# A change to a kernel

A Trainium2 kernel in raw Bass. Each change is traced through the code before it is run; then its result is given, and at the end why.

## The inputs

From the reference program:

~~~python
D_MODEL = 1024
BATCH = 1
SEQ = 1024
DEPTH = 1
CHUNK = 64
EPS = 1e-6
A_HEADS = 8
A_HEAD_DIM = 64
A_WIDTH = A_HEADS * A_HEAD_DIM
A_PAST_CHUNKS = 8
A_BAND = A_PAST_CHUNKS + 1
A_MAX_REL = 128
B_HEADS = 4
B_HEAD_DIM = 128
B_WIDTH = B_HEADS * B_HEAD_DIM
CONV_K = 4
FFN_HIDDEN = ((8 * D_MODEL + 3 * 256 - 1) // (3 * 256)) * 256
N_MOD = 6
IN_SIZES = (A_WIDTH, A_WIDTH, A_WIDTH, 3 * B_WIDTH, B_WIDTH, B_HEADS, B_HEADS, D_MODEL, D_MODEL)
IN_DIM = sum(IN_SIZES)
IN_SPLITS = tuple(int(s) for s in np.cumsum(IN_SIZES)[:-1])
kernel_name = "hybrid_chunk_attn_gated_deltanet_adaln"
_drawn_inputs = setup_inputs
def setup_inputs(seed: int = 0) -> dict:
    key = jax.random.key(seed)
    ks = jax.random.split(key, 18)
    f32 = jnp.float32
    def nrm(k, shape, scale):
        return jax.random.normal(k, shape, f32) * scale
    x = nrm(ks[0], (BATCH, SEQ, D_MODEL), 1.0)
    c = nrm(ks[1], (BATCH, D_MODEL), 1.0)
    w_ada = nrm(ks[2], (DEPTH, D_MODEL, N_MOD * D_MODEL), 0.5 * D_MODEL ** -0.5)
    b_ada = nrm(ks[3], (DEPTH, N_MOD * D_MODEL), 0.02)
    norm1_g = 1.0 + nrm(ks[4], (DEPTH, D_MODEL), 0.02)
    norm2_g = 1.0 + nrm(ks[5], (DEPTH, D_MODEL), 0.02)
    w_in = nrm(ks[6], (DEPTH, D_MODEL, IN_DIM), D_MODEL ** -0.5)
    rel_table = nrm(ks[7], (DEPTH, A_HEADS, 2 * A_MAX_REL + 1), 0.2)
    w_conv = nrm(ks[8], (DEPTH, CONV_K, 3 * B_WIDTH), CONV_K ** -0.5)
    a_log = jnp.log(jax.random.uniform(ks[9], (DEPTH, B_HEADS), f32, 1.0, 16.0))
    dt = jnp.exp(jax.random.uniform(ks[10], (DEPTH, B_HEADS), f32, math.log(1e-3), math.log(1e-1)))
    dt_bias = dt + jnp.log(-jnp.expm1(-dt))
    gdn_norm_g = 1.0 + nrm(ks[11], (DEPTH, B_HEAD_DIM), 0.02)
    w_branch_a = nrm(ks[12], (DEPTH, A_WIDTH, D_MODEL), A_WIDTH ** -0.5)
    w_branch_b = nrm(ks[13], (DEPTH, B_WIDTH, D_MODEL), B_WIDTH ** -0.5)
    w_out = nrm(ks[14], (DEPTH, D_MODEL, D_MODEL), D_MODEL ** -0.5)
    w_ffn_in = nrm(ks[15], (DEPTH, D_MODEL, 2 * FFN_HIDDEN), D_MODEL ** -0.5)
    w_ffn_out = nrm(ks[16], (DEPTH, FFN_HIDDEN, D_MODEL), FFN_HIDDEN ** -0.5)
    final_g = 1.0 + nrm(ks[17], (D_MODEL,), 0.02)
    return {"x": x, "c": c, "w_ada": w_ada, "b_ada": b_ada, "norm1_g": norm1_g,
            "norm2_g": norm2_g, "w_in": w_in, "rel_table": rel_table, "w_conv": w_conv,
            "a_log": a_log, "dt_bias": dt_bias, "gdn_norm_g": gdn_norm_g,
            "w_branch_a": w_branch_a, "w_branch_b": w_branch_b, "w_out": w_out,
            "w_ffn_in": w_ffn_in, "w_ffn_out": w_ffn_out, "final_g": final_g}
def setup_inputs(seed=0):
    import zlib
    import numpy as np
    out = dict(_drawn_inputs(seed))
    spreads = {}
    factors = {'b_ada': 3.085,
     'norm1_g': 8.0,
     'norm2_g': 8.0,
     'rel_table': 8.0,
     'a_log': 3.767,
     'gdn_norm_g': 8.0,
     'final_g': 2.881}
    for name, (base, spread) in spreads.items():
        noise = np.random.default_rng([zlib.crc32(name.encode()), seed]).standard_normal(out[name].shape)
        drawn = base * np.exp(spread * noise) if base else spread * noise
        out[name] = jnp.asarray(drawn.astype(out[name].dtype))
    for name, factor in factors.items():
        out[name] = (out[name] * factor).astype(out[name].dtype)
    return out
~~~

## The kernel

This version passes the check below. Parts that the changes do not touch are left out, as marked.

~~~python
from contextlib import ExitStack
import concourse.bass as bass
from concourse import mybir
F32 = mybir.dt.float32
F32R = mybir.dt.float32r
I32 = mybir.dt.int32
ALU = mybir.AluOpType
ACT = mybir.ActivationFunctionType
AX_X = mybir.AxisListType.X
P = 128
S = 1024
D = 1024
KT = D // P
NT = S // P
HALF = S // 2
EPS = 1e-6
# ... lines 17 to 36 left out
SH1, SC1, GT1, SH2, SC2, GT2 = (8 * n for n in range(6))
# ... lines 38 to 42 left out
    def __init__(self, eng, sem, base=0):
        self.eng, self.sem, self.base, self.n = eng, sem, base, 0
    def link(self, ins):
        ins.then_inc(self.sem, 1)
        self.n += 1
        self.eng.wait_ge(self.sem, self.base + self.n)
def bc(ap, n):
    return ap.unsqueeze(2).broadcast_to([ap.shape[0], ap.shape[1], n])
def bc_mid(ap, n):
    return ap.unsqueeze(1).broadcast_to([ap.shape[0], n, ap.shape[1]])
def heads(ap):
    return ap.rearrange("p (h c) -> p h c", h=B_H)
def rsqrt(ch, eng, v, y, t):
    ch.link(eng.tensor_scalar(t.bitcast(I32), v.bitcast(I32), 1, None, ALU.arith_shift_right))
    ch.link(eng.tensor_scalar(y.bitcast(I32), t.bitcast(I32), -1.0, RSQRT_MAGIC, ALU.mult, ALU.add))
    for _ in range(3):
        ch.link(eng.tensor_tensor(t, y, y, ALU.mult))
        ch.link(eng.scalar_tensor_tensor(t, t, -0.5, v, ALU.mult, ALU.mult))
        ch.link(eng.scalar_tensor_tensor(y, t, 1.5, y, ALU.add, ALU.mult))
RSQRT_LINKS = 11
def hybrid_layer(nc, x, c, w_ada, b_ada, norm1_g, norm2_g, w_in, rel_rev, w_conv, a_log, dt_bias,
                 gdn_norm_g, w_branch_a, w_branch_b, w_out, w_ffn_in, w_ffn_out, final_g, out):
    with ExitStack() as ctx:
# ... lines 66 to 71 left out
        def sem(name):
            return ctx.enter_context(nc.semaphore(name))
# ... lines 74 to 87 left out
        act_hi = sb("act_hi", [P, KT, S], F32R)
        act_lo = sb("act_lo", [P, KT, S], F32R)
        w_raw = sb("w_raw", [P, NR, KT, P])
        w_hi = sb("w_hi", [P, 2, KT, P], F32R)
        w_lo = sb("w_lo", [P, 2, KT, P], F32R)
        est = sb("est", [P, 2, S])
        tmp = sb("tmp", [P, S])
        ident = sb("ident", [P, P])
        ones = sb("ones", [P, P])
        incl = sb("incl", [P, P])
        after = sb("after", [P, P])
# ... lines 99 to 101 left out
        modT = sb("modT", [P, 48])
        gs = sb("gs", [P, KT])
        gs2 = sb("gs2", [P, KT])
        gt1h = sb("gt1h", [P, KT])
# ... lines 106 to 108 left out
        ss = sb("ss", [P, NT])
        rr = sb("rr", [P, NT])
        rt = sb("rt", [P, NT])
# ... lines 112 to 132 left out
        dg0 = tmp[:, :].rearrange("p (t q) -> p t q", t=NT)
        with ExitStack() as st1:
# ... lines 135 to 164 left out
            bias = sbin(st1, "bias", [P, 2, 2 * P])
# ... lines 166 to 174 left out
            a_raw = sbin(st1, "a_raw", [P, 2, KT, P])
# ... lines 176 to 180 left out
        with ExitStack() as st3:
            xT = sbin(st3, "xT", [P, KT, S])
# ... lines 183 to 187 left out
        with ExitStack() as st4:
            sbin(st4, "xT_kept", [P, KT, S])
            frow = sbin(st4, "frow", [P, NT, D])
            gbc = sbin(st4, "gbc", [P, D])
        with ExitStack() as pst:
            ps = [psin(pst, f"ps{n}", [P, S]) for n in range(2)]
            aS = psin(pst, "aS", [P, S])
            aT = psin(pst, "aT", [P, HALF])
            gps = psin(pst, "gps", [P, HALF])
        with ExitStack() as pst2:
            pm = [psin(pst2, f"pm{n}", [P, S]) for n in range(4)]
# ... lines 199 to 208 left out
        xn_ready, hi_ready, lo_ready = sem("xn_ready"), sem("hi_ready"), sem("lo_ready")
        raw_in = [sem(f"raw_in{n}") for n in range(NR)]
        wa_in = sem("wa_in")
        whi_ready, wlo_ready, dense_mm = sem("whi_ready"), sem("wlo_ready"), sem("dense_mm")
# ... lines 213 to 238 left out
            "at_mm", "at_read", "pv_mm", "pv_read", "ya_stored"))
        ya_free, yb_free = sem("ya_free"), sem("yb_free")
        y_in = [sem(f"y_in{n}") for n in range(4)]
        z_in = [sem("z_in0"), sem("z_in1")]
        yz_ready, yhi_ready, ylo_ready = sem("yz_ready"), sem("yhi_ready"), sem("ylo_ready")
# ... lines 244 to 249 stand in the diff
        gth_ready, gu_read, hhi_ready, hlo_ready = sem("gth_ready"), sem("gu_read"), sem("hhi_ready"), sem("hlo_ready")
        gbc_in, ft_mm, ss_read = sem("gbc_in"), sem("ft_mm"), sem("ss_read")
        row_ready, out_stored = sem("row_ready"), sem("out_stored")
        D_CONV, D_A, D_B, D_M, D_O, D_F = 5, 13, 29, 45, 53, 61
        def raw_count(ds, i=0):
# ... lines 255 to 264 left out
        Q_AT = {s: q for q, s in enumerate(GSLOT)}
# ... lines 266 to 280 left out
            return t[:, h * P:(h + 1) * P]
        def ext_skew(h):
            v = ext_d[bass.ds(h, 1), P - 1:P - 1 + P * (EXT - 1)]
            return v.rearrange("a (p n) -> (a p) n", n=EXT - 1)[:, 0:2 * P]
        def diagonal(t, d):
# ... lines 286 to 291 stand in the diff
            def load_unit(ds, i, view, col):
                if ds >= NR:
                    sp.wait_ge(wlo_ready, ds - NR + 1 + 4 * i)
                sp.dma_start(w_raw[:, ds % NR], view[:, :, bass.ds(col, P)]).then_inc(raw_in[ds % NR], 16)
            for row, v in ((V_C, c), (V_ADA, b_ada), (V_N1, norm1_g), (V_N2, norm2_g), (V_NG, gdn_norm_g)):
# ... lines 297 to 305 left out
            def load_ada(n):
                if n >= 2:
                    sp.wait_ge(mod_mm, n - 1)
                for e, col in enumerate((SH1 * P, SC1 * P)):
                    sp.dma_start(adab[:, n % 2, :, e * 256:(e + 1) * 256],
                                 w_ada_v[:, :, col + n * 256:col + (n + 1) * 256]).then_inc(ada_in[n % 2], 16)
# ... lines 312 to 331 left out
            def store_conv(d):
                sp.wait_ge(est_ready, d)
                sp.dma_start(qkvb_d[group(d) * P:(group(d) + 1) * P, :], est[:, d % 2, :])\
# ... lines 335 to 343 left out
            for d in range(2, D_A):
# ... lines 345 to 351 left out
                if d == 8:
                    sp.wait_ge(xT_stored, 16)
                    sp.wait_ge(lo_ready, KT)
# ... lines 355 to 385 left out
            def next_gst(t):
                after_step(t, Q_TV)
                load_gst(t + 1, slice(0, 8), gst_in)
# ... lines 389 to 468 left out
            def projection_b(i, last):
# ... lines 470 to 476 left out
                for e in range(2):
                    sp.dma_start(bias[:, e, :], ext_skew(i * 2 + e)).then_inc(bias_in, 16)
# ... lines 479 to 489 left out
            def load_merge_unit(ds, i):
                sp.wait_ge(wlo_ready, ds - NR + 1 + 4 * i)
# ... lines 492 to 495 left out
            def load_y(k):
                src = ya_d[k * P:(k + 1) * P, :] if k < 4 else yb_d[(k - 4) * P:(k - 3) * P, P:P + S]
                sp.dma_start(yst[:, (k + 1) % 4, :], src).then_inc(y_in[k % 4], 16)
# ... lines 499 to 528 left out
            sp.wait_ge(dense_mm, D_O)
            sp.wait_ge(pair_free, 10)
            sp.dma_start(xT[:, :, :], xT_d.rearrange("(k p) t -> p k t", p=P)).then_inc(xT_in, 16)
# ... lines 532 to 555 left out
            sp.dma_start(gbc[:, :], bass.AP(final_g.tensor, 0, [[0, P], [1, D]])).then_inc(gbc_in, 16)
# ... lines 557 to 561 left out
        def _(pool):
# ... lines 563 to 565 left out
            pool.memset(ident[:, :], 0.0).then_inc(pool_chain, 1)
            pool.memset(ones[:, :], 1.0).then_inc(pool_chain, 1)
# ... lines 568 to 593 left out
            pool.tensor_scalar(ext[:, P - 1:EXT], rrow[:, :], rrow[:, 0:1], 1.0 / SCALE,
                               ALU.subtract, ALU.mult).then_inc(ext_ready, 1)
# ... lines 596 to 599 left out
            def store(ds, i, dst):
# ... lines 601 to 604 left out
                pool.dma_start(dst, est[:, ds % 2, :]).then_inc(est_stored[ds % 2], 16)
# ... lines 606 to 628 left out
            pool.wait_ge(lo_ready, KT)
# ... lines 630 to 664 left out
            def gdn_slot(t, s):
# ... lines 666 to 676 left out
                if q == Q_TV:
# ... lines 678 to 681 left out
                    pool.tensor_tensor(Xm[:, :], Xm[:, :], vn[:, :], ALU.add).then_inc(xm_ready, 1)
# ... lines 683 to 710 left out
        def _(pe):
            for s in (adam_mm, ast_free[0], ast_free[1], gdn_mm, o_mm):
                pe.sem_inc(s, LEAD)
            def dense_k(ds, k, dst, hi, lo, first, last):
                for n, (wt, at) in enumerate(((w_hi, hi), (w_hi, lo), (w_lo, hi))):
                    for h in range(2):
                        cols = slice(h * HALF, (h + 1) * HALF)
                        ins = pe.matmul(dst[:, cols], wt[:, ds % 2, k, :], at[:, cols],
                                        start=(first and n == 0), stop=(last and n == 2))
                return ins
            def unit_k(ds, i, k, dst):
                if k == 0:
                    pe.wait_ge(wlo_ready, ds + 1 + 4 * i)
# ... lines 724 to 728 left out
                if k == KT - 1:
                    ins.then_inc(dense_mm, 1)
            def in_step(k0, k1):
                steps = [(d, k) for k in range(k0, min(k1, 6)) for d in range(2)]
                return steps + [(d, k) for d in range(2) for k in range(max(k0, 6), k1)]
            def units01(n):
                for d, k in in_step(2 * n, 2 * n + 2):
                    if d == 0:
                        pe.wait_ge(lo_ready, k + 1)
                    ins = dense_k(d, k, ps[d], act_hi[:, k, :], act_lo[:, k, :], k == 0, k == 7)
                    if k == 7:
                        ins.then_inc(dense_mm, 1)
# ... lines 741 to 743 left out
            pe.transpose(gps[:, 0:n], vrow[:, :], ident[0:n, 0:n]).then_inc(vecT_mm, 1)
# ... lines 745 to 758 left out
            pe.wait_ge(wlo_ready, 2)
            for n in range(4):
# ... lines 761 to 765 left out
                for q in range(4):
                    col = 8 * (q // 2) + 2 * n + q % 2
# ... lines 768 to 874 left out
            with pe.Fori(0, 4) as i:
                for s in range(32):
# ... lines 877 to 879 left out
                    if s % 4 == 3:
                        a = s // 4
                        pe.wait_ge(asc_ready, i * ADA_PER + a + 3)
                        pe.matmul(aS[:, bass.ds(i * ADA_PER + a, 1)], asc[:, a % 2, :], ones[:, 0:1],
                                  start=True, stop=True).then_inc(adam_mm, 1)
            def attention_slot(i, s):
                for m in range(16):
                    e, qt = divmod(m, NT)
                    nk_ = min(BAND, qt + 1)
                    rows = slice(e * A_D, (e + 1) * A_D)
# ... lines 890 to 895 left out
                    if s == SC_AT[m + 1]:
# ... lines 897 to 901 left out
                        for kt in range(nk_):
                            dst = aT[:, kt * P:(kt + 1) * P] if kt < 4 else fifth(s)
                            ins = pe.transpose(dst, Pm[:, kt * P:(kt + 1) * P], ident[:, :])
# ... lines 905 to 921 left out
                for e in range(2):
                    if s == VT_AT[e]:
# ... lines 924 to 930 left out
                        rows = slice(e * A_D, (e + 1) * A_D)
                        for kt in range(NT):
                            ins = pe.transpose(aT[:, kt * A_D:(kt + 1) * A_D], ast[rows, 2, kt * P:(kt + 1) * P],
                                               ident[rows, rows])
# ... lines 935 to 944 left out
            def merge_k(b, k):
                ins = dense_k(D_M + b, k, pm[2 * (b % 2) + k // 4], y_hi[:, k, :], y_lo[:, k, :],
                              k % 4 == 0, k % 4 == 3)
                if k == 7:
                    ins.then_inc(dense_mm, 1)
            pe.wait_ge(wlo_ready, D_M + 2)
            for b, k in in_step(0, 8):
                pe.wait_ge(ylo_ready, k + 1)
                merge_k(b, k)
            for b in range(2, 8):
                d = D_M + b
                pe.wait_ge(wlo_ready, d + 1)
# ... lines 957 to 963 stand in the diff
                    pe.wait_ge(pair_free, 9)
                if b >= 4:
                    pe.wait_ge(x2_ready, b - 3)
                for k in range(8):
                    if b == 0:
# ... lines 969 to 990 stand in the diff
                    pe.wait_ge(wlo_ready, ds + 1 + 8 * i)
                    if e == 0 and n > 1:
                        pe.wait_ge(gu_read, n + 4 * i if read is None else read)
                    for k in range(KT):
                        ins = dense_k(ds, k, pm[e + (2 if n == 1 else 0)], act_hi[:, k, :], act_lo[:, k, :],
                                      k == 0, k == 7)
                    ins.then_inc(dense_mm, 1)
            def ffn_out(p, i, bs):
                for b in bs:
# ... lines 1000 to 1003 left out
                    dst = pm[2 + b % 2]
                    for e in range(2):
                        for n, (wt, at) in enumerate(((o_hi, h_hi), (o_hi, h_lo), (o_lo, h_hi))):
                            for h in range(2):
                                cols = slice(h * HALF, (h + 1) * HALF)
                                ins = pe.matmul(dst[:, cols], wt[:, e, b * P:(b + 1) * P], at[:, p % 2, e, cols],
                                                start=(e == 0 and n == 0), stop=(e == 1 and n == 2))
                    ins.then_inc(o_mm, 1)
            def ffn_body(n, i, read=None):
                gate_up(2 * n, i, read)
# ... lines 1014 to 1025 stand in the diff
                ffn_body(2, it)
                ffn_body(3, it)
            ffn_body(10, 0)
            ffn_out(10, 0, range(8))
            token_sums(1)
            for t in range(NT):
                if t >= 4:
                    pe.wait_ge(row_ready, t - 3)
# ... lines 1034 to 1040 stand in the diff
        @block.scalar
        def _(act):
            for s in (gdn_read, exp_ready, pv_read, at_read):
                act.sem_inc(s, LEAD)
            def split_hi(ds, i=0):
                act.wait_ge(raw_in[ds % NR], raw_count(ds, i))
                if ds >= 2:
                    act.wait_ge(dense_mm, ds - 1 + 4 * i)
                act.activation(w_hi[:, ds % 2], w_raw[:, ds % NR], ACT.Copy).then_inc(whi_ready, 1)
# ... lines 1050 to 1055 left out
            for t in range(NT):
# ... lines 1057 to 1059 left out
                act.activation(tmp[:, :], xr[:, t % 4, :], ACT.Square, accum_out=ss[:, t:t + 1])\
# ... lines 1061 to 1070 left out
            split_hi(0)
            split_hi(1)
            for n in range(4):
                if n < 3:
                    ada_rows(n + 1)
                for k in (2 * n, 2 * n + 1):
                    act.wait_ge(xn_ready, k + 1)
                    act.activation(act_hi[:, k, :], est[:, k % 2, :], ACT.Identity,
                                   bias=modT[:, SH1 + k:SH1 + k + 1]).then_inc(hi_ready, 1)
# ... lines 1080 to 1089 left out
            def pre_squares(t):
# ... lines 1091 to 1094 left out
                for h in range(B_H):
                    act.activation(hd(junk, h), hd(pk[:, e, 0], h), ACT.Square, accum_out=ssq[:, 0, t, h:h + 1])\
                        .then_inc(ssk_ready, 1)
            def query_squares(t):
# ... lines 1099 to 1104 left out
                for h in range(B_H):
                    ins = act.activation(hd(junk, h), hd((gps, aT)[e], h), ACT.Square,
                                         accum_out=ssq[:, 1, t, h:h + 1])
                ins.then_inc(pre_read[e], 1)
            def evac_conv(ds, i, col, beside=lambda: None):
                act.wait_ge(dense_mm, ds + 1 + 4 * i)
# ... lines 1111 to 1116 left out
                act.activation(est[:, ds % 2, :], ps[ds % 2][:, :], ACT.Copy, scale=col).then_inc(tap_ready, 1)
                split_hi(ds + 2, i)
                beside()
                act.wait_ge(taps_ready, ds + 4 * i)
                act.activation(tmp[:, :], est[:, ds % 2, :], ACT.Tanh).then_inc(th_ready, 1)
            for d in range(D_CONV):
                if d == 0:
                    split_hi(2)
                    act.wait_ge(lo_ready, KT)
                    act.activation(est[0:8, 0, :], ps[0][0:8, :], ACT.Copy).then_inc(ab_read, 1)
# ... lines 1127 to 1134 left out
            act.activation(eg[:, :, :, :].rearrange("p a t h -> p (a t h)"), aS[:, HALF:HALF + 96], ACT.Exp)\
                .then_inc(eg_ready, 1)
            act.wait_ge(lo_ready, KT)
            act.wait_ge(xT_stored, 16)
            for d in range(D_CONV, D_A):
                def beside():
# ... lines 1141 to 1147 left out
                    else:
                        for k in range(KT):
# ... lines 1150 to 1156 left out
            def gdn_read_act(t, q, order=None):
                dst = {Q_TV: vn, Q_T0: Tm, Q_Y5: Tm, Q_Z: zt, Q_W: Tm}.get(q)
                if dst is not None:
                    act.wait_ge(gdn_mm, t * NQ + q + 1 + LEAD)
                    act.activation(dst[:, :], gps[:, :], ACT.Copy).then_inc(gdn_read, 1)
# ... lines 1162 to 1165 left out
                if q == Q_KY:
                    act.wait_ge(gdn_read, t * NQ + Q_AY + 1 + LEAD)
                    for h in range(B_H):
                        act.activation(hd(junk, h), hd(om, h), ACT.Square, accum_out=sso[:, h:h + 1])\
                            .then_inc(sso_ready, 1)
            def evac(ds, i, kind):
                act.wait_ge(dense_mm, ds + 1 + 4 * i)
                act.wait_ge(est_ready, ds - 1 + 4 * i)
                if kind == "z":
                    act.activation(tmp[:, :], ps[ds % 2][:, :], ACT.Tanh, scale=0.5).then_inc(th_ready, 1)
                else:
                    act.wait_ge(conv_stored[ds % 2], 32)
                    act.wait_ge(est_stored[ds % 2], 16 * ((ds - 1) // 2 - 2) + 32 * i)
                    if kind == "copy":
                        act.activation(est[:, ds % 2, :], ps[ds % 2][:, :], ACT.Copy).then_inc(est_ready, 1)
                    else:
                        act.activation(est[:, ds % 2, :], ps[ds % 2][:, :], ACT.Tanh, scale=0.5)\
                            .then_inc(est_ready, 1)
                split_hi(ds + 2, i)
# ... lines 1185 to 1212 left out
            def exp_act(i, s):
                for m in range(16):
                    if s == SC_AT[m]:
                        w = min(BAND, m % NT + 1) * P
                        act.wait_ge(negm_ready, i * 16 + m + 1)
                        act.activation(Pm[:, 0:w], aS[:, 0:w], ACT.Exp, scale=SCALE, bias=negm[:, m % 2:m % 2 + 1],
# ... lines 1219 to 1224 left out
                    exp_act(i, s)
                    if s % 8 == 0 and s:
                        evac(D_B + s // 8 - 1, i, "tanh")
                attention_act(i, 32)
                evac(D_B + 3, i, "tanh")
# ... lines 1230 to 1236 stand in the diff
                act.wait_ge(y_in[k % 4], 16 * (k // 4 + 1))
                if k >= 4:
                    act.wait_ge(yz_ready, k - 3)
                act.activation(y_hi[:, k, :], yst[:, (k + 1) % 4, :], ACT.Copy).then_inc(yhi_ready, 1)
            for b in range(8):
# ... lines 1242 to 1255 stand in the diff
                if ahead:
                    split_hi(ds + 2, 2 * i)
                act.wait_ge(gu_read, n + 4 * i)
                act.activation(est[:, 0, :], pm[2 if n == 1 else 0][:, :], ACT.Tanh, scale=0.5)\
                    .then_inc(gth_ready, 1)
                if ahead:
                    split_hi(ds + 3, 2 * i)
                act.wait_ge(gu_read, n + 1 + 4 * i)
                act.activation(h_hi[:, (n // 2) % 2, n % 2, :], est[:, 1, :], ACT.Copy).then_inc(hhi_ready, 1)
# ... lines 1265 to 1285 left out
        def _(dve):
# ... lines 1287 to 1289 left out
            def split_lo(ds, i=0):
                dve.wait_ge(whi_ready, ds + 1 + 4 * i)
                dve.tensor_tensor(w_lo[:, ds % 2], w_raw[:, ds % NR], w_hi[:, ds % 2].bitcast(F32), ALU.subtract)\
                    .then_inc(wlo_ready, 1)
            dve.wait_ge(act_chain, 1)
            ch.link(dve.scalar_tensor_tensor(cs[:, :], cth[:, :], 1.0, vT[:, V_C:V_C + 8], ALU.add, ALU.mult))
# ... lines 1296 to 1298 left out
            def evac_x(t):
                dve.wait_ge(xt_mm, t + 1)
                dve.tensor_copy(xT0[:, :, t * P:(t + 1) * P], ps[t % 2][:, :].rearrange("p (k q) -> p k q", k=KT))\
                    .then_inc(xt_read, 1)
            def ada_sum(n):
                dve.wait_ge(ada_in[n % 2], 32 * (n // 2 + 1))
                dst = asum[:, n % 2, :]
                ch.link(dve.tensor_scalar(dst, adab[:, n % 2, 0, :], cs[:, 0:1], None, ALU.mult))
                for k in range(1, 5):
                    ins = dve.scalar_tensor_tensor(dst, adab[:, n % 2, k, :], cs[:, k:k + 1], dst,
                                                   ALU.mult, ALU.add)
# ... lines 1310 to 1315 left out
            ch.link(dve.tensor_scalar(ss[:, :], ss[:, :], 1.0 / D, EPS, ALU.mult, ALU.add))
            rsqrt(ch, dve, ss[:, :], rr[:, :], rt[:, :])
            dve.wait_ge(consts_ready, 3)
            dve.tensor_tensor(dg0, bc_mid(ident[:, :], NT), bc(rr[:, :], P), ALU.mult).then_inc(diag_ready, 1)
            dve.wait_ge(xt_read, NT)
            ada_sum(0)
            split_lo(0)
            split_lo(1)
            def norm_scale(k, x_t, gain, rb, n0):
                if k >= 2:
                    dve.wait_ge(lo_ready, n0 + k - 1)
                dve.scalar_tensor_tensor(est[:, k % 2, :], x_t, gain, rb, ALU.mult, ALU.mult).then_inc(xn_ready, 1)
            def norm_lo(k, sh, n0):
                dve.wait_ge(hi_ready, n0 + k + 1)
                dve.scalar_tensor_tensor(act_lo[:, k, :], est[:, k % 2, :], modT[:, sh + k:sh + k + 1],
                                         act_hi[:, k, :].bitcast(F32), ALU.add, ALU.subtract).then_inc(lo_ready, 1)
            def both(v):
                return v.rearrange("p (a k) -> p a k", a=2)
            for n in range(4):
# ... lines 1335 to 1337 left out
                two = slice(2 * n, 2 * n + 2)
                dve.tensor_tensor(both(modT[:, 0:16])[:, :, two], both(gps[:, 0:16])[:, :, two],
                                  both(vT[:, V_ADA:V_ADA + 16])[:, :, two], ALU.add).then_inc(mod_ready, 1)
                dve.wait_ge(mod_ready, n + 1)
                ch.link(dve.scalar_tensor_tensor(gs[:, two], modT[:, SC1 + 2 * n:SC1 + 2 * n + 2], 1.0,
                                                 vT[:, V_N1 + 2 * n:V_N1 + 2 * n + 2], ALU.add, ALU.mult))
                if n == 0:
                    dve.wait_ge(rb_mm, 1)
                for k in (2 * n, 2 * n + 1):
                    norm_scale(k, xT0[:, k, :], gs[:, k:k + 1], aS[:, :], 0)
                for k in (2 * n, 2 * n + 1):
                    norm_lo(k, SH1, 0)
# ... lines 1350 to 1363 left out
            def conv(ds, i, taps):
# ... lines 1365 to 1373 left out
                dve.scalar_tensor_tensor(e, tmp[:, :], 1.0, e, ALU.add, ALU.mult).then_inc(est_ready, 1)
# ... lines 1375 to 1437 left out
            def gdn_dve(t, q):
# ... lines 1439 to 1451 left out
                if q == Q_U6:
                    dve.wait_ge(gdn_mm, done + LEAD)
                    dve.tensor_tensor(Uf[:, :], Um[:, :], gps[:, :], ALU.subtract).then_inc(gdn_read, 1)
                if q == Q_V:
                    dve.wait_ge(gdn_mm, done + LEAD)
                    dve.tensor_tensor(ym[:, :], zt[:, :], gps[:, :], ALU.subtract).then_inc(gdn_read, 1)
                if q == Q_AY:
                    dve.wait_ge(gdn_mm, done + LEAD)
                    dve.tensor_tensor(om[:, :], om[:, :], gps[:, :], ALU.add).then_inc(gdn_read, 1)
# ... lines 1461 to 1466 left out
            def gdn_out(t):
# ... lines 1468 to 1473 left out
                dve.tensor_tensor(heads(on[:, :]), heads(om[:, :]), bc(ro[:, :], P), ALU.mult).then_inc(on_ready, 1)
# ... lines 1475 to 1482 left out
            with dve.Fori(0, 4) as i:
                ch = Chain(dve, vec_chain, i * LINKS_A + base)
                for s in range(32):
                    if s in Q_AT:
                        gdn_dve(i, Q_AT[s])
                    if s % 8 == 0 and s:
                        split_lo(D_A + s // 8 + 1, i)
# ... lines 1490 to 1494 left out
                dve.scalar_tensor_tensor(est[:, (D_A + 3) % 2, :], tmp[:, :], 1.0, ps[(D_A + 3) % 2][:, :],
                                         ALU.add, ALU.mult).then_inc(est_ready, 1)
                split_lo(D_A + 5, i)
# ... lines 1498 to 1501 left out
            dve.tensor_tensor(modT[:, 16:48], aS[:, 0:32], vT[:, V_ADA + 16:V_ADA + 48], ALU.add).then_inc(ada_all, 1)
            dve.wait_ge(ada_all, 1)
            ch.link(dve.scalar_tensor_tensor(gs2[:, :], modT[:, SC2:SC2 + 8], 1.0, vT[:, V_N2:V_N2 + 8],
                                             ALU.add, ALU.mult))
            ch.link(dve.tensor_scalar(gt1h[:, :], modT[:, GT1:GT1 + 8], 0.5, None, ALU.mult))
            ch.link(dve.tensor_scalar(gt2h[:, :], modT[:, GT2:GT2 + 8], 0.5, None, ALU.mult))
            base += ch.n
            def scores_dve(i, m):
# ... lines 1510 to 1513 left out
                ins = dve.tensor_tensor(near, near, bias[:, e, 2 * P - min(w, 2 * P):2 * P], ALU.add)
# ... lines 1515 to 1531 left out
            with dve.Fori(0, 4) as i:
                ch = Chain(dve, vec_chain, i * LINKS_B + base)
                dve.wait_ge(bias_in, i * 32 + 32)
                ch.link(dve.memset(bias[0:A_D, :, 3 * A_D:4 * A_D], NEG))
                for s in range(32):
# ... lines 1537 to 1544 left out
                    if s % 8 == 0 and s:
                        split_lo(D_B + s // 8 + 1, i)
                gdn_out(i + 4)
                split_lo(D_B + 5, i)
# ... lines 1549 to 1555 left out
            def y_lo_part(k):
                dve.wait_ge(yhi_ready, k + 1)
                dve.tensor_tensor(y_lo[:, k, :], yst[:, (k + 1) % 4, :], y_hi[:, k, :].bitcast(F32), ALU.subtract)\
# ... lines 1559 to 1569 left out
            for b in range(8):
                split_lo(D_M + b + 2)
                e = est[:, b % 2, :]
                dve.wait_ge(gate_in, 32 * (b + 1))
                dve.wait_ge(dense_mm, D_M + b + 1)
                ch.link(dve.scalar_tensor_tensor(e, gst2[:, 0, :], 1.0, pm[2 * (b % 2)][:, :], ALU.add, ALU.mult))
                dve.scalar_tensor_tensor(tmp[:, :], gst2[:, 1, :], 1.0, pm[2 * (b % 2) + 1][:, :],
                                         ALU.add, ALU.mult).then_inc(pair_free, 1)
                dve.wait_ge(pair_free, b + 3)
                dve.tensor_tensor(e, e, tmp[:, :], ALU.add).then_inc(merged_ready, 1)
                dve.wait_ge(mhi_ready, b + 1)
                dve.tensor_tensor(act_lo[:, b, :], e, act_hi[:, b, :].bitcast(F32), ALU.subtract)\
# ... lines 1582 to 1613 stand in the diff
                if ahead:
                    split_lo(ds + 2, 2 * i)
                dve.wait_ge(gth_ready, n + 1 + 4 * i)
                ch.link(dve.scalar_tensor_tensor(est[:, 0, :], est[:, 0, :], 1.0, pm[2 if n == 1 else 0][:, :],
                                                 ALU.add, ALU.mult))
                if ahead:
                    split_lo(ds + 3, 2 * i)
                dve.wait_ge(dense_mm, ds + 2 + 8 * i)
                if n >= 2:
                    dve.wait_ge(hhi_ready, n + 4 * i)
                dve.tensor_tensor(est[:, 1, :], est[:, 0, :], pm[3 if n == 1 else 1][:, :], ALU.mult)\
# ... lines 1625 to 1627 left out
                dve.tensor_tensor(h_lo[:, (n // 2) % 2, n % 2, :], est[:, 1, :],
                                  h_hi[:, (n // 2) % 2, n % 2, :].bitcast(F32), ALU.subtract)\
                    .then_inc(hlo_ready, 1)
            def split_o(p, i):
                for e in range(2):
                    dve.wait_ge(ohi_ready, 2 * p + e + 1 + 4 * i)
                    dve.tensor_tensor(o_lo[:, e, :], f_raw[:, e, :], o_hi[:, e, :].bitcast(F32), ALU.subtract)\
                        .then_inc(olo_ready, 1)
            def accumulate(p, i, bs):
                for b in bs:
# ... lines 1638 to 1640 left out
                    dve.scalar_tensor_tensor(xT[:, b, :], pm[2 + b % 2][:, :], gt2h[:, b:b + 1], xT[:, b, :],
                                             ALU.mult, ALU.add).then_inc(po_free, 1)
# ... lines 1643 to 1661 left out
            for b in range(8):
                add_squares(1, b - 1)
                accumulate(10, 0, [b])
            token_rsqrt(1)
            dve.wait_ge(gbc_in, 16)
            for t in range(NT):
                dve.wait_ge(ft_mm, t + 1)
                dve.scalar_tensor_tensor(frow[:, t, :], pm[(t + 1) % 4][:, :], rr[:, t:t + 1], gbc[:, :],
# ... lines 1670 to 1672 left out
def kernel(**inputs):
# ... lines 1674 to 1687 left out
    args.append(nc.dram_tensor("out_0_dram", (S, D), F32, kind="ExternalOutput").ap())
    hybrid_layer(nc, *args)
    r = _run(nc, [arrays], core_ids=[0])
    return r.results[0]["out_0_dram"].reshape(1, S, D)
~~~

## The check

Each version is built for the chip and then run in the instruction-level simulator with its race detector on. The run must end, and the outputs must be finite and agree with the reference within bounds. A version can fail by a data race, a semaphore race, a deadlock, NaN or inf, wrong values, a read of memory that it has not written, or a refusal by the build. The simulator fills memory that was never written with NaN and refuses most reads of bytes that still belong to an earlier tile. The race detector takes semaphore waits and drains, with what follows from them, as order. Queue order serves between TensorE's matmuls and transposes, except in the row-tile case below; on another engine it does not order a compute instruction's write after an earlier compute instruction's read, whatever the distance. It also counts as data races, when nothing orders them, two engines on one PSUM bank and 32-partition quadrant, reads included; two matmuls from different row tiles of one tiling mode into one bank and quadrant; and two Pool instructions in which different Q7 cores both read or both write the same 16 partitions, the cores being counted from each operand's start partition. A wait on an engine's compute instruction covers its earlier compute instructions. Most reads of SBUF or PSUM bytes last written under another tensor's name are refused, padding included.

## Change 1, to the kernel above

~~~diff
--- before.py
+++ after.py
@@ -244,6 +244,7 @@
         gate_in, merged_ready, pair_free = sem("gate_in"), sem("merged_ready"), sem("pair_free")
         mhi_ready, mlo_ready = sem("mhi_ready"), sem("mlo_ready")
         xT_in, x2_ready, sq_ready, sqs_ready = sem("xT_in"), sem("x2_ready"), sem("sq_ready"), sem("sqs_ready")
+        half_mm = sem("half_mm")
         ss2_mm, diag2_ready, rb2_mm = sem("ss2_mm"), sem("diag2_ready"), sem("rb2_mm")
         o_in = [sem("o_in0"), sem("o_in1")]
         ohi_ready, olo_ready, o_mm, po_free = sem("ohi_ready"), sem("olo_ready"), sem("o_mm"), sem("po_free")
@@ -286,6 +287,8 @@
             return heads(t[d * BLK:(d + 1) * BLK, :])[:, :, d * BLK:(d + 1) * BLK]
         def diagonal_d(dram_t, t, d):
             return dram_t[bass.ds(t, 1)].rearrange("a (h d) i j -> (a d) i h j", h=B_H)[d]
+        def half(h):
+            return slice(h * HALF, (h + 1) * HALF)
         block = ctx.enter_context(nc.Block())
         @block.sync
         def _(sp):
@@ -957,7 +960,7 @@
                 pe.wait_ge(pair_free, b + 1)
                 for k in range(8):
                     merge_k(b, k)
-            for b in range(8):
+            for b in range(6):
                 d = D_O + b
                 pe.wait_ge(wlo_ready, d + 1)
                 if b == 0:
@@ -969,22 +972,50 @@
                         pe.wait_ge(mlo_ready, k + 1)
                     ins = dense_k(d, k, pm[b % 4], act_hi[:, k, :], act_lo[:, k, :], k == 0, k == 7)
                 ins.then_inc(dense_mm, 1)
+            def dense_half(ds, h, k, dst):
+                for n, (wt, at) in enumerate(((w_hi, act_hi), (w_hi, act_lo), (w_lo, act_hi))):
+                    ins = pe.matmul(dst[:, half(h)], wt[:, ds % 2, k, :], at[:, k, half(h)],
+                                    start=(k == 0 and n == 0), stop=(k == 7 and n == 2))
+                return ins
+            def half_sums(h):
+                pe.wait_ge(sqs_ready, 6 + h)
+                for n, src in enumerate((tmp[:, :], est[:, 1, :])):
+                    if n:
+                        pe.wait_ge(sq_ready, 8 + 2 * h)
+                    for t in range(4):
+                        col = h * HALF + n * 4 + t
+                        ins = pe.matmul(pm[2][:, col:col + 1], src[:, col - n * 4 - t + t * P:col - n * 4 - t + (t + 1) * P],
+                                        ones[:, 0:1], start=True, stop=True)
+                ins.then_inc(ss2_mm, 1)
+            def half_scales(h):
+                pe.wait_ge(diag2_ready, h + 1)
+                for t in range(4 * h, 4 * h + 4):
+                    ins = pe.matmul(pm[3][:, t * P:(t + 1) * P], ones[:, :], dg0[:, t, :], start=True, stop=True)
+                ins.then_inc(rb2_mm, 1)
+            for b in (6, 7):
+                pe.wait_ge(wlo_ready, D_O + b + 1)
+                pe.wait_ge(x2_ready, b - 3)
+                for k in range(8):
+                    ins = dense_half(D_O + b, 0, k, pm[b % 4])
+                ins.then_inc(half_mm, 1)
+            for b in (6, 7):
+                for k in range(8):
+                    ins = dense_half(D_O + b, 1, k, pm[b % 4])
+                    if (b, k) == (6, 3):
+                        half_sums(0)
+                    if (b, k) == (7, 1):
+                        half_scales(0)
+                ins.then_inc(dense_mm, 1)
             def token_sums(norm):
-                for n, (count, src) in enumerate(((None, tmp[:, :]), (8 * norm + 8, est[:, 1, :]))):
+                for n, (count, src) in enumerate(((None, tmp[:, :]), (10 * norm + 8, est[:, 1, :]))):
                     if count is None:
-                        pe.wait_ge(sqs_ready, 6 * norm + 6)
+                        pe.wait_ge(sqs_ready, 7 * norm + 6)
                     else:
                         pe.wait_ge(sq_ready, count)
                     for t in range(NT):
                         ins = pe.matmul(pm[0][:, n * 8 + t:n * 8 + t + 1], src[:, t * P:(t + 1) * P], ones[:, 0:1],
                                         start=True, stop=True)
                 ins.then_inc(ss2_mm, 1)
-            token_sums(0)
-            pe.wait_ge(x2_ready, 8)
-            pe.wait_ge(diag2_ready, 1)
-            for t in range(NT):
-                ins = pe.matmul(pm[3][:, t * P:(t + 1) * P], ones[:, :], dg0[:, t, :], start=True, stop=True)
-            ins.then_inc(rb2_mm, 1)
             def gate_up(n, i, read=None):
                 for e in range(2):
                     ds = D_F + 2 * n + e
@@ -1014,12 +1045,18 @@
                 ffn_out(n - 1, i, range(4))
                 gate_up(2 * n + 1, i)
                 ffn_out(n - 1, i, range(4, 8))
-            pe.wait_ge(wlo_ready, D_F + 2)
-            for e, k in in_step(0, KT):
-                pe.wait_ge(lo_ready, KT + k + 1)
-                ins = dense_k(D_F + e, k, pm[e], act_hi[:, k, :], act_lo[:, k, :], k == 0, k == 7)
-                if k == 7:
-                    ins.then_inc(dense_mm, 1)
+            for h in range(2):
+                for e in range(2):
+                    pe.wait_ge(wlo_ready, D_F + e + 1)
+                    for k in range(KT):
+                        pe.wait_ge(lo_ready, KT + 8 * h + k + 1)
+                        ins = dense_half(D_F + e, h, k, pm[e])
+                        if h == 0 and (e, k) == (0, 3):
+                            half_sums(1)
+                        if h == 0 and (e, k) == (1, 3):
+                            half_scales(1)
+                    if h:
+                        ins.then_inc(dense_mm, 1)
             gate_up(1, 0)
             ffn_body(1, 0, read=1)
             with pe.Fori(0, 4) as it:
@@ -1034,7 +1071,7 @@
                 if t == 0:
                     pe.wait_ge(po_free, 8 * 11 + 2)
                 if t == 3:
-                    pe.wait_ge(ss_read, 2)
+                    pe.wait_ge(ss_read, 3)
                 for k in range(KT):
                     ins = pe.transpose(pm[(t + 1) % 4][:, k * P:(k + 1) * P], xT[:, k, t * P:(t + 1) * P], ident[:, :])
                 ins.then_inc(ft_mm, 1)
@@ -1230,7 +1267,7 @@
             gdn_read_act(NT, Q_TO, 0)
             def squares(norm, b):
                 if b >= 3:
-                    act.wait_ge(sqs_ready, 6 * norm + b - 2)
+                    act.wait_ge(sqs_ready, 7 * norm + b - 2)
                 act.activation(tmp[:, :] if b == 0 else est[:, b % 2, :], xT[:, b, :], ACT.Square)\
                     .then_inc(sq_ready, 1)
             for k in range(8):
@@ -1242,14 +1279,31 @@
                 split_hi(D_M + b + 2)
                 act.wait_ge(merged_ready, b + 1)
                 act.activation(act_hi[:, b, :], est[:, b % 2, :], ACT.Copy).then_inc(mhi_ready, 1)
-            for b in range(8):
+            for b in range(6):
                 split_hi(D_O + b + 2)
                 act.wait_ge(x2_ready, b + 1)
                 squares(0, b)
+            def half_squares(b, h):
+                act.wait_ge(sqs_ready, b - 2)
+                act.wait_ge(x2_ready, b + 1 + 2 * h)
+                act.activation(est[:, b % 2, half(h)], xT[:, b, half(h)], ACT.Square)\
+                    .then_inc(sq_ready, 1)
+            def half_hi(h, k):
+                act.wait_ge(xn_ready, KT + 8 * h + k + 1)
+                act.activation(act_hi[:, k, half(h)], est[:, k % 2, half(h)], ACT.Identity,
+                               bias=modT[:, SH2 + k:SH2 + k + 1]).then_inc(hi_ready, 1)
+            half_squares(6, 0)
+            half_squares(7, 0)
+            split_hi(D_F)
+            half_squares(6, 1)
+            for k in range(3):
+                half_hi(0, k)
+            split_hi(D_F + 1)
+            half_squares(7, 1)
+            for k in range(3, KT):
+                half_hi(0, k)
             for k in range(KT):
-                act.wait_ge(xn_ready, KT + k + 1)
-                act.activation(act_hi[:, k, :], est[:, k % 2, :], ACT.Identity,
-                               bias=modT[:, SH2 + k:SH2 + k + 1]).then_inc(hi_ready, 1)
+                half_hi(1, k)
             def ffn_hidden(n, i, ahead=True):
                 ds = D_F + 2 * n
                 act.wait_ge(dense_mm, ds + 1 + 8 * i)
@@ -1582,32 +1636,77 @@
                     .then_inc(mlo_ready, 1)
             def add_squares(norm, b):
                 if 1 <= b <= 6:
-                    dve.wait_ge(sq_ready, 8 * norm + b + 1)
+                    dve.wait_ge(sq_ready, 10 * norm + b + 1)
                     if b > 1:
-                        dve.wait_ge(sqs_ready, 6 * norm + b - 1)
+                        dve.wait_ge(sqs_ready, 7 * norm + b - 1)
                     dve.tensor_tensor(tmp[:, :], tmp[:, :], est[:, b % 2, :], ALU.add).then_inc(sqs_ready, 1)
             def token_rsqrt(norm):
-                dve.wait_ge(ss2_mm, norm + 1)
+                dve.wait_ge(ss2_mm, 2 * norm + 1)
                 ch.link(dve.tensor_copy(rt[:, :], pm[0][:, 8:16]))
                 dve.tensor_tensor(ss[:, :], pm[0][:, 0:8], rt[:, :], ALU.add).then_inc(ss_read, 1)
-                dve.wait_ge(ss_read, norm + 1)
+                dve.wait_ge(ss_read, 2 * norm + 1)
                 ch.link(dve.tensor_scalar(ss[:, :], ss[:, :], 1.0 / D, EPS, ALU.mult, ALU.add))
                 rsqrt(ch, dve, ss[:, :], rr[:, :], rt[:, :])
             dve.wait_ge(xT_in, 16)
-            for b in range(8):
+            for b in range(6):
                 split_lo(D_O + b + 2)
                 add_squares(0, b - 1)
                 dve.wait_ge(dense_mm, D_O + b + 1)
                 dve.scalar_tensor_tensor(xT[:, b, :], pm[b % 4][:, :], gt1h[:, b:b + 1], xT[:, b, :],
                                          ALU.mult, ALU.add).then_inc(x2_ready, 1)
-            token_rsqrt(0)
-            dve.tensor_tensor(dg0, bc_mid(ident[:, :], NT), bc(rr[:, :], P), ALU.mult).then_inc(diag2_ready, 1)
-            dve.wait_ge(rb2_mm, 1)
+            add_squares(0, 5)
+            def half_x2(b, h):
+                dve.wait_ge(*((half_mm, b - 5) if h == 0 else (dense_mm, D_O + b + 1)))
+                dve.scalar_tensor_tensor(xT[:, b, half(h)], pm[b % 4][:, half(h)], gt1h[:, b:b + 1], xT[:, b, half(h)],
+                                         ALU.mult, ALU.add).then_inc(x2_ready, 1)
+            def half_add(h):
+                dve.wait_ge(sq_ready, 7 + 2 * h)
+                dve.wait_ge(sqs_ready, 5)
+                dve.tensor_tensor(tmp[:, half(h)], tmp[:, half(h)], est[:, 0, half(h)], ALU.add)\
+                    .then_inc(sqs_ready, 1)
+            def half_rsqrt(h):
+                two = slice(4 * h, 4 * h + 4)
+                sums = pm[2][:, h * HALF:h * HALF + 8]
+                dve.wait_ge(ss2_mm, h + 1)
+                ch.link(dve.tensor_copy(rt[:, two], sums[:, 4:8]))
+                dve.tensor_tensor(ss[:, two], sums[:, 0:4], rt[:, two], ALU.add).then_inc(ss_read, 1)
+                dve.wait_ge(ss_read, h + 1)
+                ch.link(dve.tensor_scalar(ss[:, two], ss[:, two], 1.0 / D, EPS, ALU.mult, ALU.add))
+                rsqrt(ch, dve, ss[:, two], rr[:, two], rt[:, two])
+                dve.tensor_tensor(dg0[:, two], bc_mid(ident[:, :], 4), bc(rr[:, two], P), ALU.mult)\
+                    .then_inc(diag2_ready, 1)
+            def half_norm(h, k):
+                j = KT + 8 * h + k
+                if k == 0:
+                    dve.wait_ge(rb2_mm, h + 1)
+                if k >= 2:
+                    dve.wait_ge(lo_ready, j - 1)
+                if k < KT:
+                    dve.scalar_tensor_tensor(est[:, k % 2, half(h)], xT[:, k, half(h)], gs2[:, k:k + 1],
+                                             pm[3][:, half(h)], ALU.mult, ALU.mult).then_inc(xn_ready, 1)
+                if k:
+                    dve.wait_ge(hi_ready, j)
+                    dve.scalar_tensor_tensor(act_lo[:, k - 1, half(h)], est[:, (k - 1) % 2, half(h)],
+                                             modT[:, SH2 + k - 1:SH2 + k], act_hi[:, k - 1, half(h)].bitcast(F32),
+                                             ALU.add, ALU.subtract).then_inc(lo_ready, 1)
+            half_x2(6, 0)
+            half_x2(7, 0)
+            half_add(0)
+            half_rsqrt(0)
+            half_x2(6, 1)
+            split_lo(D_F)
+            for k in range(3):
+                half_norm(0, k)
+            half_x2(7, 1)
+            half_add(1)
+            for k in range(3, 6):
+                half_norm(0, k)
+            split_lo(D_F + 1)
+            half_rsqrt(1)
+            for k in range(6, KT + 1):
+                half_norm(0, k)
             for k in range(KT + 1):
-                if k < KT:
-                    norm_scale(k, xT[:, k, :], gs2[:, k:k + 1], pm[3][:, :], KT)
-                if k:
-                    norm_lo(k - 1, SH2, KT)
+                half_norm(1, k)
             dve.sem_inc(po_free, 2)
             def ffn_hidden(n, i, ahead=True, between=lambda: None):
                 ds = D_F + 2 * n
~~~

### Trace

1. Hunks in order.
 - New semaphore `half_mm` and helper `half(h)`.
 - PE: the D_O loop shrinks to b 0..5. `dense_half`, `half_sums` (pm[2]) and `half_scales` (pm[3]) handle b 6 and 7 by halves.
 - `token_sums` gets thresholds 10·norm+8 and 7·norm+6. The first FFN pair runs half by half in pm[0] and pm[1].
 - The final PE wait becomes `ss_read` 3.
 - Act: `squares` threshold is 7·norm; `half_squares`, `half_hi` and moved `split_hi(D_F)`, `split_hi(D_F + 1)` are added.
 - DVE: thresholds change; `half_x2`, `half_add`, `half_rsqrt` and `half_norm` act on xT, est, tmp/dg0, rr, rt, ss and act_lo.

2. Counts of x2_ready, sq_ready, sqs_ready.
 - DVE issues x2: 6 in the loop, then (6,0)=7, (7,0)=8, (6,1)=9, (7,1)=10. `half_squares` waits b+1+2h: 7, 8, 9, 10, an exact match.
 - Act squares: 1..6, then (6,0)=7, (7,0)=8, (6,1)=9, (7,1)=10. `half_add` waits 7 and 9; `half_sums` waits 8 and 10. Both match.
 - sqs: `add_squares(0, b-1)` gives b=1..4 in the loop and `add_squares(0, 5)` the fifth; `half_add` gives 6 and 7. `half_sums` waits 6+h.
 - In norm 1, squares are 11..18 and sums 8..13. `add_squares` waits 10+b+1, and `token_sums(1)` waits 13 and 18. These agree.

3. Other counts.
 - ss2_mm is 1, 2, then 3 from `token_sums(1)`; `token_rsqrt(1)` waits 2·1+1=3. ss_read is 1, 2, 3, and PE waits 3 before reusing pm[0] at t=3.
 - xn, hi and lo each start at 8. `half_norm(h,k)` has j=8+8h+k. Its xn becomes j+1, which `half_hi` waits for. The lo part for k-1 waits hi_ready j, exactly the hi of k-1. Writing est[k%2] needs the lo of k-2, count j-1, which is the wait. At k=8, j=16 or 24 and only the lo part runs.
 - PE waits KT+8h+k+1: 9..16, then 17..24. All agree.

4. Weights. The loops of b 0..5 split up to unit D_O+7=60. PE waits wlo 60 and 61 for units 59 and 60, which are met. `split_hi(61)` waits dense_mm 60 and overwrites slot 1, last used by unit 59. Is unit 59's second half finished? dense_mm 60 comes only after the h=1 pass of b=6, so yes. `split_hi(62)` waits 61, after b=7. For the FFN pair, dense_mm 62 and 63 come only at `if h:`, after both halves, so slots 1 and 0 stay intact through both passes.

5. PSUM banks. Each pm[n] is 4 KiB, two banks: pm[2] is banks 4, 5 and pm[3] is banks 6, 7 when counted from pm[0]; `half(h)` is exactly one bank.
 - PE b=6 h0 writes bank 4 after x2_ready 3 (the b=2 read); b=7 h0 writes bank 6 after x2_ready 4.
 - `half_x2(6, 0)` reads bank 4 while PE is on banks 6 or 5, so no collision.
 - `half_sums(0)` writes bank 4 columns 0..7 after sqs_ready 6, issued by DVE after both first-half reads. Does its `start=True` damage the open group of b=6 h1? That group is in bank 5. The Trainium skill's PSUM page says a first matmul clears bits over its own 2 KiB bank only, so the group survives. The eight single-column outputs each start and stop, and clearing bits leaves data.
 - `half_scales(0)` writes bank 6 during the bank 7 group, after diag2_ready 1, which follows `half_x2(7, 0)`.
 - `half_sums(1)` writes bank 5 at columns 512..519, after sqs 7, which follows the `half_x2(6, 1)` read. `half_scales(1)` writes bank 7 after diag2 2, which follows `half_x2(7, 1)`. Meanwhile `half_norm(0,k)` reads bank 6. These are disjoint.

6. Slices in `half_sums`. For h=1, n=1, t=2: col=518, source start is 518-4-2+256=768, i.e. 512+2·128, correct. The reader uses `sums[:, 0:4]` and `sums[:, 4:8]`, giving tokens 4..7.

7. Alias of tmp and dg0. `dg0[:, 0:4]` is tmp[0:512]. DVE writes it after ss2_mm 1, when PE has read the first half. tmp's second half still holds the partial sums, read by `half_add(1)`; the first diagonal leaves them alone. `dg0[:, 4:8]` is written after ss2_mm 2. The operand shapes are all [128,4,128].

8. est halves. `half_squares(6, 1)` writes est[0] half 1 while DVE writes est[0] half 0: different bytes. Its previous reader was the add of b=4, covered by sqs 4; b=7 is covered by sqs 5. Does `half_norm(0, 1)` overwrite est[1] half 0 while PE sums it? rb2_mm 1 follows `half_sums(0)` on PE, whose matmuls complete in order. `half_norm(1, 0)` and `(1,1)` are held likewise by rb2_mm 2, after the DVE add and PE's second sums. The DVE write after its own earlier read is ordered through that same chain.

9. act_hi and act_lo. Half 0 of k=0 is overwritten after xn 9, hence after rb2_mm 1, issued after b=7's h0 pass. PE's b=7 h1 tail reads only half 1 of both. Half 1 is overwritten after rb2_mm 2, which follows dense_mm 61's matmul. In xT, every half read was written before that chain began.

10. Deadlock run.
 - PE h0 passes release half_mm 1, 2; DVE x2 7, 8; Act squares 7, 8; DVE add 6; PE sums; DVE diagonal 1; dense_mm 60 frees `split_hi(61)`, `half_x2(6, 1)`, then `split_lo(61)`.
 - PE scales at (7,1) free `half_norm(0, 0..2)`, needing hi 9 and 10. Act has passed `half_squares(6, 1)` and produces 9..11.
 - PE gives dense_mm 61; Act runs `split_hi(62)`, then `half_squares(7, 1)` with x2 10. DVE adds (sq 9) and runs k=3..5, reaching lo 13.
 - PE's e=0 needs lo 12 before `half_sums(1)`: met. DVE's `split_lo(62)` and `half_rsqrt(1)` proceed, then k=6..8 reach lo 16. PE e=1 reaches `half_scales(1)` with diag2 2 present. DVE h=1 follows. No cycle appears.

11. Removed waits. Removed are PE's `x2_ready` 8 and `wlo_ready` D_F+2. pm[0], pm[1] writes now follow lo_ready 9, itself after the b=4 and b=5 reads. `gate_up(1, 0)` writes pm[2], pm[3] with no gu_read wait; PE has already passed lo_ready 24, which follows DVE's last pm[3] read at `half_norm(1, 7)` and the sums reads. Act's first FFN tanh into est[0] follows dense_mm 62, itself behind lo_ready 24.

12. Chain links rise by 13, from one 13-link rsqrt to two. Earlier code shows `base += ch.n`, which adapts; the base of the FFN chain is in left-out lines, as are SP waits near the FFN loads. The total semaphore count cannot be formed. Operands are legal: PE writes PSUM, DVE takes one PSUM input, and the dense operands remain F32R.

13. Weighing: every printed count, bank and alias closes. The riskiest new access is the `half_sums(0)` write into bank 4 amid an open group of pm[2], closed by `pe.wait_ge(sqs_ready, 6 + h)` and the bank-wide zero region. The remaining doubt lies in left-out lines. The forecast is a pass.

Verdict before the run: it passes the check (chance of passing: 87 in 100).

### Result

The version passed the check. It also gave the right result on a Trainium2 chip.

## Why change 1 passed

A near version deadlocked:

~~~text
DeadlockException: Deadlock detected!
simulate(): machine quiescent with 64 timeline(s) still parked — deadlock:
  core 0 I-4404: parked on SemWait { wait: SyncWait { sync_type: semaphore, id: 131, ant_name: Some("lo_ready"), wait_mode: sem_ge_imm, wait_value: Some(14), wait_reg: None }, receive_overhead_ns: 29 }
  core 0 I-6939: parked on SemWait { wait: SyncWait { sync_type: semaphore, id: 129, ant_name: Some("xn_ready"), wait_mode: sem_ge_imm, wait_value: Some(15), wait_reg: None }, receive_overhead_ns: 8 }
[cut]
~~~

From that version to this one:

~~~diff
--- before.py
+++ after.py
@@ -1052,5 +1052,5 @@
                         pe.wait_ge(lo_ready, KT + 8 * h + k + 1)
                         ins = dense_half(D_F + e, h, k, pm[e])
-                        if h == 0 and (e, k) == (0, 5):
+                        if h == 0 and (e, k) == (0, 3):
                             half_sums(1)
                         if h == 0 and (e, k) == (1, 3):
~~~

The riskiest place is where PE issues `half_sums(1)` inside the first FFN unit, because DVE needs those sums before it can finish the first-half norm. Before `half_rsqrt(1)`, DVE runs `half_norm(0, k)` only up to k = 5. `lo_ready` therefore stands at 8 + 5 = 13 and `xn_ready` at 14. `half_rsqrt(1)` then waits for `ss2_mm` 2, which `half_sums(1)` gives.

In this version PE issues the sums at `(e, k) == (0, 3)`, after a wait for `lo_ready` 8 + 3 + 1 = 12. That count is reachable, so DVE goes on to `half_norm(0, 6)`.

The near version had `(0, 5)`, behind a wait for 14. Lo 14 comes only from `half_norm(0, 6)`, which follows `half_rsqrt(1)`, so a cycle closes. The message fits: `lo_ready` with `wait_value: Some(14)` is PE at k = 5, and `xn_ready` with 15 is Act in `half_hi(0, 6)`. DVE's wait on `ss2_mm` is likely among the cut entries.

The deciding rule comes from the code: each engine's stream runs in program order, so a wait must not need a count that its own engine's later instruction enables. The message confirms it.

The trace in hindsight. Step 10 decided it: "PE's e=0 needs lo 12 before `half_sums(1)`: met", against the lo 13 that DVE reaches unaided. That leaves a margin of one, and the near version's 14 exceeds it. The recounts of `x2_ready`, `sq_ready`, `sqs_ready`, banks, slices and the 13 added chain links agree with the code. One detail is false: step 11 lists the wait for `wlo_ready` D_F + 2 as removed, but `pe.wait_ge(wlo_ready, D_F + e + 1)` keeps it for e = 1 and only moves it; the verdict does not depend on it. Step 12 rested on left-out lines: the FFN chain base, SP waits and semaphore total. The pass settles these doubts for the simulator, and the separate chip run gave the right result. Naming the write into bank 4 as the riskiest access missed how narrow the lo 12 against 13 margin was, though step 10 closed it.

To carry over. When one engine's work is interleaved into another stage's loop, compare the count it has already waited for at that point with the highest count the other engine can reach before it needs that work.
